# A change to a kernel

A Trainium2 kernel in raw Bass. Each change is traced through the code before it is run; then its result is given, and at the end why.

## The inputs

From the reference program:

~~~python
D_MODEL = 1024
BATCH = 1
SEQ = 256
DEPTH = 1
DEC_BATCH = 8
DEC_SEQ = 1
PAST_LEN = 1024
PAGE_SIZE = 128
HEAD_DIM = 64
NSA_HEADS = 8
NSA_GROUPS = 2
NSA_HPG = NSA_HEADS // NSA_GROUPS
CMP_BLK = 32
CMP_STRIDE = 16
SEL_BLK = 64
N_SEL = 16
WINDOW = 512
MOBA_HEADS = 8
MOBA_BLK = 256
MOBA_TOPK = 3
N_BUCKETS = 32
MAX_DISTANCE = 1024
PEER_HEADS = 8
PEER_N_KEYS = 128
PEER_HALF = 128
PEER_TOPK = 16
N_EXPERTS = PEER_N_KEYS * PEER_N_KEYS
NSA_QB = 64
MOBA_QB = 16
PEER_BLK = 256
DN_ALPHA = (2 * DEPTH) ** 0.25
DN_BETA = (8 * DEPTH) ** -0.25
LN_EPS = 1e-5
NEG = -1e30
SPLIT_SIZES = (NSA_HEADS * HEAD_DIM, 4 * NSA_GROUPS * HEAD_DIM, 2 * NSA_GROUPS * HEAD_DIM,
               3 * NSA_HEADS, MOBA_HEADS * HEAD_DIM, 2 * MOBA_HEADS * HEAD_DIM, 2 * D_MODEL)
N_IN = sum(SPLIT_SIZES)
kernel_name = 'hybrid_nsa_moba_peer_step'
_drawn_inputs = setup_inputs
def setup_inputs(seed: int = 0) -> dict:
    key = jax.random.key(seed)
    ks = jax.random.split(key, 24)
    f32 = jnp.float32
    n_pages = PAST_LEN // PAGE_SIZE
    n_pool = (DEC_BATCH * n_pages * 5) // 4
    win_len = min(WINDOW, PAST_LEN)
    def nrm(k, shape, scale):
        return jax.random.normal(k, shape, f32) * scale
    page_table = jax.random.permutation(ks[5], n_pool)[:DEC_BATCH * n_pages].reshape(DEC_BATCH, n_pages).astype(jnp.int32)
    return {
        'x_prompt': nrm(ks[0], (BATCH, SEQ, D_MODEL), 1.0),
        'x_sample': nrm(ks[1], (DEC_BATCH, DEC_SEQ, D_MODEL), 1.0),
        'cache_nsa': nrm(ks[2], (DEPTH, n_pool, PAGE_SIZE, 4, NSA_GROUPS, HEAD_DIM), 1.0),
        'cache_moba': nrm(ks[3], (DEPTH, n_pool, PAGE_SIZE, 2, MOBA_HEADS, HEAD_DIM), 1.0),
        'state_nsa_win': nrm(ks[4], (DEPTH, DEC_BATCH, win_len, 2, NSA_GROUPS, HEAD_DIM), 1.0),
        'page_table': page_table,
        'w_in': nrm(ks[6], (DEPTH, D_MODEL, N_IN), D_MODEL ** -0.5),
        'nsa_cmp_pe': nrm(ks[7], (DEPTH, 2, CMP_BLK, HEAD_DIM), 0.02),
        'nsa_cmp_w': nrm(ks[8], (DEPTH, 2, CMP_BLK, HEAD_DIM, HEAD_DIM), (CMP_BLK * HEAD_DIM) ** -0.5),
        'w_branch_a': nrm(ks[9], (DEPTH, NSA_HEADS * HEAD_DIM, D_MODEL), (NSA_HEADS * HEAD_DIM) ** -0.5),
        'w_branch_b': nrm(ks[10], (DEPTH, MOBA_HEADS * HEAD_DIM, D_MODEL), (MOBA_HEADS * HEAD_DIM) ** -0.5),
        'w_out': nrm(ks[11], (DEPTH, D_MODEL, D_MODEL), DN_BETA * D_MODEL ** -0.5),
        'ln1_g': 1.0 + nrm(ks[12], (DEPTH, D_MODEL), 0.02),
        'ln1_b': nrm(ks[13], (DEPTH, D_MODEL), 0.02),
        'peer_wq': nrm(ks[14], (DEPTH, D_MODEL, PEER_HEADS * 2 * PEER_HALF), D_MODEL ** -0.5),
        'peer_keys': nrm(ks[15], (DEPTH, PEER_HEADS, 2, PEER_N_KEYS, PEER_HALF), PEER_HALF ** -0.5),
        'peer_u': nrm(ks[16], (DEPTH, N_EXPERTS, D_MODEL), D_MODEL ** -0.5),
        'peer_v': nrm(ks[17], (DEPTH, N_EXPERTS, D_MODEL), DN_BETA),
        'ln2_g': 1.0 + nrm(ks[18], (DEPTH, D_MODEL), 0.02),
        'ln2_b': nrm(ks[19], (DEPTH, D_MODEL), 0.02),
        'rel_bias': nrm(ks[20], (N_BUCKETS, NSA_HEADS + MOBA_HEADS), 0.5),
    }
def setup_inputs(seed=0):
    import zlib
    import numpy as np
    out = dict(_drawn_inputs(seed))
    spreads = {}
    factors = {'nsa_cmp_pe': 3.829, 'ln2_g': 2.91, 'ln2_b': 2.842}
    for name, (base, spread) in spreads.items():
        noise = np.random.default_rng([zlib.crc32(name.encode()), seed]).standard_normal(out[name].shape)
        drawn = base * np.exp(spread * noise) if base else spread * noise
        out[name] = jnp.asarray(drawn.astype(out[name].dtype))
    for name, factor in factors.items():
        out[name] = (out[name] * factor).astype(out[name].dtype)
    return out
~~~

## The kernel

This version passes the check below. Parts that the changes do not touch are left out, as marked.

~~~python
import math
from contextlib import ExitStack
import concourse.bass as bass
from concourse import mybir
F32 = mybir.dt.float32
U32 = mybir.dt.uint32
I32 = mybir.dt.int32
ALU = mybir.AluOpType
ACT = mybir.ActivationFunctionType
AXX = mybir.AxisListType.X
P = 128
D = 1024
KD = D // P
TP = 256
NB = 8
T = TP + NB
HD = 64
# ... lines 18 to 22 left out
NCMP_D = PAST // 16 - 1
# ... lines 24 to 35 left out
W_MRG = W_CONV + 2
W_BRANCH = W_MRG + 16
W_OUT = W_BRANCH + 8
W_Q = W_OUT + 8
NW = W_Q + 16
RING = 8
PGRING = 3
PGW = 640
STRIP = 32
STRIPS = P // STRIP
UNROLL = 2
GROUPS = 8
HEAD_T = 2
SLOTS = 8
# ... lines 50 to 58 stand in the diff
C_HM = C_MASKC + 2
C_GSUM = C_HM + 8
C_SELB = C_GSUM + ROWS
C_IDX = C_SELB + 8
C_DIAG = C_IDX + 16
# ... lines 64 to 74 left out
def ring_slots():
    slots, before, loads, last, count = [], [], [], {}, {}
    for n in range(NW):
# ... lines 78 to 82 left out
        slot = n % RING if n < W_MRG else (n - W_MRG) % PGRING if n < W_BRANCH else (n - W_BRANCH + PGRING) % RING
# ... lines 84 to 87 left out
        last[slot] = n
# ... lines 89 to 91 left out
W_SLOT, W_BEFORE, W_LOADS = ring_slots()
# ... lines 93 to 105 left out
    def loose(self, ins):
        self.off += 1
        ins.then_inc(self.sem, 1)
    def settle(self):
        self.eng.wait_ge(self.sem, self.base + self.off)
    def enter(self, i, per, first=0):
        self.start, self.per = self.base + self.off, per
# ... lines 113 to 116 left out
def hybrid_layer(nc, a):
    ctx = ExitStack()
    with ctx:
# ... lines 120 to 124 left out
        x_n = sb("x_n", [P, 3, D])
# ... lines 126 to 128 left out
        ring = sb("ring", [P, RING, D])
        big = sb("big", [P, 16384])
        pg_r = sb("pg_r", [P, NPG * PGW])
        ps = ctx.enter_context(nc.psum_tensor("ps", [P, 8, 512], F32))
# ... lines 133 to 137 left out
        ident = cst[:, C_ID:C_ID + P]
        feat = feat_r[:, :].rearrange("p (n t) -> p n t", t=T)
        xT = xT_r[:, :].rearrange("p (k t) -> p k t", t=T)
# ... lines 141 to 145 left out
        xT2_flat = feat_r[:, T_KC * T:(T_KC + KD) * T]
        xT2 = xT2_flat.rearrange("p (k t) -> p k t", t=T)
        o_n = big[:, 0:2048].rearrange("p (t h d) -> p t h d", t=2, h=16)
        qz = big[:, 2048:3072].rearrange("p (m r t) -> p m r t", m=2, r=2)
        s_p = big[:, 3072:4608].rearrange("p (r c) -> p r c", r=2)
        pT = big[:, 4608:5376]
# ... lines 152 to 158 stand in the diff
        pw = big[0:ROWS, 2050:2563]
        pc = big[0:ROWS, 2563:2626]
        pTm = big[:, 2626:3138].rearrange("p (g r) -> p g r", r=ROWS)
        pTs = big[:, 3138:3650].rearrange("p (g r) -> p g r", r=ROWS)
        pTw = big[:, 3650:3906].rearrange("p (g r) -> p g r", r=ROWS)
        pTc = big[0:NCMP_D, 3906:3970]
# ... lines 165 to 167 left out
        oT = feat_r[:, 0:KD * T].rearrange("p (k t) -> p k t", t=T)
        kc_dk = sb("kc_dk", [P, NB * NCMP_D])
# ... lines 170 to 177 left out
        stats1 = sb("stats1", [P, 3, 12])
        mean_var = sb("mean_var", [P, 3, 2])
        dev1 = sb("dev1", [P, 2, 3])
        lnT = sb("lnT", [P, 2, KD])
# ... lines 182 to 187 left out
        qbd_a = qa_r[:, :].rearrange("p (b r) -> p b r", b=NB)
        ez = sb("ez", [P, 2 * ROWS + P])
        gz = sb("gz", [24, ROWS])
        pnz = sb("pnz", [NB, 4, 4 * NB])
        scores = feat_r[:, 0:4096]
# ... lines 193 to 202 stand in the diff
        oneh = kv_flat[:, 3088:3344]
        val = kv_flat[:, 3344:3376].rearrange("p (c k) -> p c k", c=2)
        idu = kv_flat[:, 3376:3408].bitcast(U32).rearrange("p (c k) -> p c k", c=2)
        idf = kv_flat[:, 3408:3440].rearrange("p (c k) -> p c k", c=2)
        fpos = kv_flat[:, 3440:3456].bitcast(U32)
        fi = kv_flat[:, 3456:3472].bitcast(U32)
# ... lines 209 to 233 left out
        w_used = sem("w_used")
# ... lines 235 to 252 left out
        od_mm, od_sb, oc_mm, or_sb, od_T, oTd_sb = (
            sem(n) for n in ("od_mm", "od_sb", "oc_mm", "or_sb", "od_T", "oTd_sb"))
        m_sb, mix_sb, ln_in, h_sb, hT_mm, hT_sb = (
            sem(n) for n in ("m_sb", "mix_sb", "ln_in", "h_sb", "hT_mm", "hT_sb"))
        keys_in, q_sb, sc_mm, sc_sb = (sem(n) for n in ("keys_in", "q_sb", "sc_mm", "sc_sb"))
# ... lines 258 to 260 left out
        uv_in = [sem(f"uv_in{i}") for i in range(SLOTS)]
# ... lines 262 to 264 left out
        nrm_sb, csh_sb = sem("nrm_sb"), sem("csh_sb")
        var_sb, std_sb = sem("var_sb"), sem("std_sb")
        mgate_sb, mixt_mm, mixt_sb, kev_sb = (sem(n) for n in ("mgate_sb", "mixt_mm", "mixt_sb", "kev_sb"))
# ... lines 268 to 272 left out
        brt_mm, m0_sb, out0_mm = (sem(n) for n in ("brt_mm", "m0_sb", "out0_mm"))
        q0_mm, q0_sb, sc0_mm, sc0_sb = (sem(n) for n in ("q0_mm", "q0_sb", "sc0_mm", "sc0_sb"))
        wo_in, lnT_in = [sem("wo_in0"), sem("wo_in1")], sem("lnT_in")
        out_w, out_kv, out_y = sem("out_w"), sem("out_kv"), sem("out_y")
        dve_own, pool_own, act_own = sem("dve_own"), sem("pool_own"), sem("act_own")
# ... lines 278 to 284 left out
        def load_values(eng, places, b):
            if b == 0:
                for half in range(2):
                    eng.wait_ge(kv_used[half], NB)
# ... lines 289 to 298 left out
        def _(sp):
            sp.dma_start(xT_r[:, :], a["xT"]).then_inc(xT_in, 16)
            def weight(n):
                if W_BEFORE[n] is not None:
                    sp.wait_ge(w_used, W_BEFORE[n] + 1)
                sp.dma_start(ring[:, W_SLOT[n], :], a["wall"][n]).then_inc(w_in[W_SLOT[n]], 16)
# ... lines 305 to 308 left out
            with sp.Fori(1, turns) as it:
                for j in range(RING):
                    sp.wait_ge(w_used, it * RING + (j + 1 - RING))
# ... lines 312 to 316 left out
            sp.wait_ge(w_used, W_CONV)
# ... lines 318 to 324 left out
            for half in range(2):
                if half == 0:
                    load_chunk(0, 0, 0, 0, None)
                    sp.dma_start(a["win_sample"][:, 0:511, :], a["win_state"][:, 1:512, :]).then_inc(out_w, 16)
                    sp.wait_ge(w_used, W_MRG)
# ... lines 330 to 336 left out
            sp.dma_start(xT2_flat, a["xT"]).then_inc(xT_in, 16)
# ... lines 338 to 345 left out
                        weight(W_MRG + i + PGRING)
            def load_out(c):
                sp.dma_start(w_out[c], a["wall"][W_OUT + 4 * c:W_OUT + 4 * c + 4].rearrange("n p k -> p n k")).then_inc(wo_in[c], 16)
            sp.wait_ge(od_mm, NB - 1)
# ... lines 350 to 358 stand in the diff
            sp.dma_start(lnT[:, :, :], a["ln1_T"]).then_inc(lnT_in, 16)
            for c in range(2):
                sp.dma_start(keysT[c], a["keysT"][:, 8 * c:8 * c + 8, :]).then_inc(keys_in, 16)
            for n in range(W_Q, W_Q + 2):
                weight(n)
            for i, nm in enumerate(("ln1_g", "ln1_b", "ln2_g", "ln2_b")):
                sp.dma_start(ln_rows[:, i, :], a[nm].broadcast_to([P, D])).then_inc(ln_in, 16)
# ... lines 366 to 368 left out
            sp.dma_start(h_scr, x_n[0:NB, 2, :]).then_inc(hs_out, 16)
            sp.wait_ge(hs_out, 16)
            sp.dma_start(h_rep, h_scr.unsqueeze(1).broadcast_to([NB, TOPK, D])).then_inc(hrep_in, 16)
            sp.wait_ge(sc_sb, 32)
# ... lines 373 to 385 left out
            sp.dma_start(a["y_prompt"][0:P, :], x_n[:, 0, :]).then_inc(out_y, 16)
            sp.wait_ge(y_sb, 2)
            sp.dma_start(a["y_prompt"][P:TP, :], x_n[:, 1, :]).then_inc(out_y, 16)
            sp.wait_ge(y_sb, 3)
            sp.dma_start(a["y_sample"], x_n[0:NB, 2, :]).then_inc(out_y, 16)
            sp.wait_ge(out_y, 48)
            sp.wait_ge(out_w, 16)
            sp.wait_ge(out_kv, 16 * 9)
        @block.gpsimd
        def _(pool):
# ... lines 396 to 402 left out
            pool.wait_ge(w_used, W_MRG)
# ... lines 404 to 408 left out
            def stage_q(j, first):
                for m, tile in ((0, T_QA), (1, T_QB)):
                    done = (qza_sb, qzb_sb)[m]
                    if not first:
                        pool.wait_ge(qk_mm, j * 4 + (m - 1))
                    for r in range(2):
                        pool.tensor_copy(qz[r * HD:(r + 1) * HD, m:m + 1, r, :],
                                         feat[r * HD:(r + 1) * HD, bass.ds(j + tile, 1), 0:TP]).then_inc(done, 1)
# ... lines 417 to 437 left out
            def fetch_turn(turn, half, idx_ap):
                zero = isinstance(turn, int) and turn == 0
                pool.tensor_copy(idx_r[:, half, :], idx_ap).then_inc(idx_st, 1)
                pool.wait_ge(idx_st, turn + 1)
                pool.sem_inc(idx_go, 1)
                for g in range(TURN_G):
                    if not zero:
                        pool.wait_ge(v_used, turn * SLOTS + (UNROLL * (g + 1) - SLOTS))
# ... lines 446 to 453 stand in the diff
                pool.wait_ge(e_sb, found(tt, h))
                pool.sem_inc(idx_go, 1)
                for i in range(HEAD_T):
                    fetch_turn(h * HEAD_T + (TURN0[tt] + i), i, eidx[:, tt, bass.ds(h * TOPK + i * SLOTS, SLOTS)])
# ... lines 458 to 464 left out
        def _(act):
            act.sem_inc(proj_sb, 2)
            act.wait_ge(pt_in, 16)
            with act.Fori(0, T_MRG // 2) as i:
                for j in range(2):
                    load_segment(act, i * 2 + (NB * NPG - 2 * (T_MRG // 2) + j), cta_in)
                    act.wait_ge(w_used, i * 2 + (j + 1))
                    nc.scalar.copy(feat[:, bass.ds(i * 2 + j, 1), :], ps[:, j:j + 1, 0:T]).then_inc(proj_sb, 1)
            act.wait_ge(w_used, T_MRG)
            nc.scalar.copy(feat[:, T_GATE, :], ps[:, 0, 0:T]).then_inc(proj_sb, 1)
# ... lines 475 to 481 left out
            for g in range(1, 12, 2):
# ... lines 483 to 487 left out
                nc.scalar.copy(dst, src if g < 8 else src[0:NB]).then_inc(kvt_a, 1)
            act.wait_ge(kvt_a, 6)
            act.wait_ge(kvt_v, 6)
            for tt in range(2):
                r = slice(tt * P, (tt + 1) * P)
                for nm, lo, hi in (("nsa_prompt", 0, 4), ("win_prompt", 4, 6), ("moba_prompt", 6, 14)):
                    act.dma_start(a[nm][r, :].rearrange("p (n c) -> p n c", c=P), kv_n[:, tt, lo:hi, :]).then_inc(out_kv, 16)
            act.dma_start(a["nsa_sample"].rearrange("p (n c) -> p n c", c=P), smp_n[:, 0:4, :]).then_inc(out_kv, 16)
            act.dma_start(a["moba_sample"].rearrange("p (n c) -> p n c", c=P), smp_n[:, 6:14, :]).then_inc(out_kv, 16)
            act.dma_start(a["win_sample"][:, 511, :].rearrange("p (n c) -> p n c", c=P), smp_n[:, 4:6, :]).then_inc(out_kv, 16)
            own = Chain(act, act_own)
            for c in range(2):
                act.wait_ge(w_used, W_CONV + c + 1)
                for g in range(2):
                    src, dst = slice((1 - g) * HD, (2 - g) * HD), slice(g * HD, (g + 1) * HD)
                    lo = 1 - g
                    nc.scalar.copy(other_p[dst, c, :], ps[src, 1 + c, 18 * g + lo:18 * g + lo + 17]).then_inc(csh_sb, 1)
# ... lines 505 to 519 left out
            def turn(u, s):
# ... lines 521 to 523 left out
                nc.scalar.copy(pT[0:rows, 0:n], ps[0:rows, 2, 0:n]).then_inc(pt_a, 1)
# ... lines 525 to 533 left out
            def merge_copy(i):
                n = W_MRG + i
                act.wait_ge(w_used, n + 1)
                if i < MRG_AHEAD:
                    nc.scalar.copy(feat[:, T_MRG + i, :], ps[:, MRG_BANK[i], 0:T]).then_inc(proj_sb, 1)
                else:
                    nc.scalar.activation(feat[:, T_MRG + i, :], ps[:, MRG_BANK[i], 0:T], ACT.Sigmoid).then_inc(proj_sb, 1)
            done = 0
# ... lines 542 to 555 left out
            def deviation(n):
                tt = n
                r = P if tt < 2 else NB
                act.wait_ge(var_sb, n + 3)
                nc.scalar.sqrt(stats[0:r, 15:16], stats[0:r, 14:15]).then_inc(std_sb, 1)
# ... lines 561 to 568 stand in the diff
            act.wait_ge(lnT_in, 16)
            features(0)
            def first_features(n):
                act.wait_ge(q0_mm, n + 1)
                if n >= 2:
                    act.wait_ge(sc0_mm, n - 1)
# ... lines 575 to 591 stand in the diff
                    act.wait_ge(sc_mm, n - 1)
                nc.scalar.copy(qT2[:, n % 2, P:T], ps[:, n % 2, P:T]).then_inc(q_sb, 1)
            def other_scores(n):
                act.wait_ge(sc_mm, n + 1)
                nc.scalar.copy(scores[:, 2048 + n * P:2048 + (n + 1) * P], ps[:, 2 + n % 2, P:2 * P]).then_inc(sc_sb, 1)
                nc.scalar.copy(scores_s[0:NB, n * P:(n + 1) * P], ps[0:NB, 2 + n % 2, 2 * P:3 * P]).then_inc(sc_sb, 1)
# ... lines 598 to 602 left out
            def weights(g, q, weight_of, sample=False):
                act.wait_ge(dot_sb, g * UNROLL + UNROLL)
                nc.scalar.activation(gel[:, q, :], dots[:, q, :], ACT.Gelu).then_inc(gel_sb, 1)
                if not (isinstance(g, int) and g < GROUPS):
                    act.wait_ge(v_used, g * UNROLL + (UNROLL - GROUPS * UNROLL))
# ... lines 608 to 614 left out
            def head_group(tt, h, q):
# ... lines 616 to 622 left out
                weights(h * GROUPS + (TURN_G * TURN0[tt] + q), q,
                        lambda s: gk[:, tt, bass.ds(h * TOPK + (q * UNROLL + s), 1)])
            def heads(tt, lo, hi):
                with act.Fori(lo, hi) as h:
                    own.enter(h, GROUPS * UNROLL, lo)
# ... lines 628 to 643 stand in the diff
                    other_features(OTHERS_AT[g - 1])
                if g - 2 in FIRST_AT:
# ... lines 646 to 656 stand in the diff
                head_group(0, 7, q)
            for q in range(GROUPS):
                head_group(1, 0, q)
            deviation(0)
            heads(1, 1, 7)
            for q in range(GROUPS):
# ... lines 663 to 669 left out
        def _(pe):
            mm, tp = nc.tensor.matmul, nc.tensor.transpose
            pe.wait_ge(xT_in, 16)
            def proj_body(it, tiles):
                for j in range(tiles):
# ... lines 675 to 678 left out
                    last.then_inc(w_used, 1)
# ... lines 680 to 704 left out
            for c in range(2):
                n = W_CONV + c
                pe.wait_ge(w_in[W_SLOT[n]], 16 * W_LOADS[n])
# ... lines 708 to 715 left out
                last.then_inc(w_used, 1)
# ... lines 717 to 727 left out
            def scores(u, j, s):
# ... lines 729 to 735 left out
                bank = 0
# ... lines 737 to 779 left out
            def decode_scores(c):
                half, b = divmod(c, NB)
# ... lines 782 to 791 left out
                at = b // 4 * STRIP
                mm(ps[at:at + STRIP, (6, 5)[half], :], qbd_a[:, b, at:at + STRIP], chunk[:, :, 512:640], start=b % 4 == 0, stop=b % 4 == 3,
                   tile_position=(0, at)).then_inc(kv_used[c % 2], 1)
# ... lines 795 to 819 left out
            mm(ps[0:ROWS, 4, 72:75], gz[:, :], cst[0:24, C_B24:C_B24 + 3], start=True, stop=True).then_inc(sd_mm, 1)
# ... lines 821 to 824 left out
            def merge_gate(i):
                n = W_MRG + i
                pe.wait_ge(w_in[W_SLOT[n]], 16 * W_LOADS[n])
# ... lines 828 to 833 left out
                last.then_inc(w_used, 1)
            pe.wait_ge(oT_v, 1)
            pe.wait_ge(imp_rd, 1)
            mm(ps[0:ROWS, 2, 0:NCMP_D], cst[0:ROWS, C_GSUM:C_GSUM + ROWS], pc, start=True, stop=True).then_inc(imp_mm, 1)
# ... lines 838 to 848 left out
            mm(ps[0:NB, 6, 328:344], cst[0:ROWS, C_SELB:C_SELB + 8], small[0:ROWS, 72:88], start=True, stop=True).then_inc(pnew_mm, 1)
            tp(ps[0:NCMP_D, 6, 256:320], pc, cst[0:ROWS, 0:ROWS]).then_inc(pdt_mm, 1)
# ... lines 851 to 854 left out
            def add_own(b):
                pe.wait_ge(od_sb, b + 1)
                mm(ps[0:4 * NB, 2, 0:P], cst[:, C_ZJ + 28 - 4 * b:C_ZJ + 60 - 4 * b], sel_n[:, b % 2, :], start=b == 0, stop=b == NB - 1)
                mm(ps[0:NB, 3, :], cst[:, C_ZE + 7 - b:C_ZE + 15 - b], sel_m[:, b % 2, :], start=b == 0, stop=b == NB - 1).then_inc(oc_mm, 1)
# ... lines 859 to 863 left out
            for b in range(NB):
# ... lines 865 to 886 left out
                mm(on, pTc[:, rb], vc_dn[:, b, :], start=False, stop=True).then_inc(od_mm, 1)
                if b:
                    add_own(b - 1)
                for i in MRG_BEHIND[b]:
                    merge_gate(i)
# ... lines 892 to 902 stand in the diff
            for n in range(8):
                w = W_BRANCH + n
# ... lines 905 to 911 stand in the diff
                last = tp(ps[:, 2, 288 + j * NB:288 + (j + 1) * NB], own_m[:, j * P:(j + 1) * P], ident[0:NB, 0:NB])
            last.then_inc(od_T, 1)
            pe.wait_ge(m0_sb, 8)
            for c in range(2):
                pe.wait_ge(wo_in[c], 16)
                for k in range(KD):
                    last = mm(ps[:, c, :], mT[:, k, first], w_out[c][:, :, k * P:(k + 1) * P], start=(k == 0), stop=(k == KD - 1))
                last.then_inc(out0_mm, 1)
            def rows_to_features(tt):
                r = P if tt < 2 else NB
                pe.wait_ge(nrm_sb, tt + 1)
# ... lines 923 to 929 stand in the diff
                for k in range(KD):
                    last = mm(ps[:, n % 2, cols], ring[:, W_SLOT[w], k * P:(k + 1) * P], xT[:, k, cols], start=(k == 0), stop=(k == KD - 1))
                last.then_inc(done, 1)
            def keys_of(n):
                return keysT[n // 8][:, n % 8, :]
            def first_query(n):
                w = W_Q + n
                pe.wait_ge(w_in[W_SLOT[w]], 16 * W_LOADS[w])
                if n >= 2:
                    pe.wait_ge(q0_sb, n - 1)
                features_times(n, first, q0_mm)
            def first_keys(n):
                pe.wait_ge(q0_sb, n + 1)
                if n >= 2:
# ... lines 944 to 968 stand in the diff
                if n >= 2:
# ... lines 970 to 976 stand in the diff
                    pe.wait_ge(mixt_sb, n - 1)
                for k in range(KD):
                    last = mm(ps[:, n % 2, others], w_out[n // 4][:, n % 4, k * P:(k + 1) * P], mT[:, k, others], start=(k == 0), stop=(k == KD - 1))
# ... lines 980 to 986 stand in the diff
                if n == 0:
                    pe.wait_ge(hT_sb, 3 * KD)
                if n >= 2:
                    pe.wait_ge(q_sb, n - 1)
                features_times(n, others, w_used)
            def other_keys(n):
                pe.wait_ge(q_sb, n + 1)
                if n >= 2:
                    pe.wait_ge(sc_sb, 2 * (n - 1))
# ... lines 996 to 1005 left out
            def add_rows(tt, h, q):
                for s in range(UNROLL):
                    slot = (q % TURN_G) * UNROLL + s
                    pe.wait_ge(diag_sb, h * TOPK + (SLOTS * TURN0[tt] + q * UNROLL + s + 1))
                    stop = isinstance(h, int) and s == UNROLL - 1 and (tt == 2 and q == TURN_G - 1 or h == 7 and q == GROUPS - 1)
                    for c in range(2):
                        row = uv_rows[:, slot, D + c * 512:D + (c + 1) * 512]
                        if tt < 2:
                            last = mm(ps[:, 4 + 2 * tt + c, :], diag[:, q, s, :], row, start=False, stop=stop)
                        else:
                            last = mm(ps[0:NB, c, :], diag[:, q, s, 0:NB], row, start=False, stop=stop)
                    last.then_inc(v_used, 1)
            pe.wait_ge(h_sb, 1)
# ... lines 1019 to 1035 stand in the diff
            pe.wait_ge(q0_sb, 16)
            pe.wait_ge(q_sb, 16)
            residual(2)
            for tt, lo in ((0, ITEM_HEADS), (1, 0)):
                with pe.Fori(lo, 7) as h:
                    for q in range(GROUPS):
# ... lines 1042 to 1047 left out
        def _(dve):
            own = Chain(dve, dve_own)
            v = nc.vector
            TT, TS, STT = v.tensor_tensor, v.tensor_scalar, v.scalar_tensor_tensor
# ... lines 1052 to 1079 left out
            for c in range(2):
                dve.wait_ge(csh_sb, 4 * (c + 1))
                half = [slice(g * HD, (g + 1) * HD) for g in range(2)]
# ... lines 1083 to 1085 left out
                for g in range(2):
                    dst = (kc_dk[:, :], vc_dT)[c].rearrange("p (b n) -> p b n", b=NB)
                    STT(dst[half[g]], ps[half[g], 4 + 2 * c + g, :].rearrange("p (b n) -> p b n", b=NB)[:, :, g:g + NCMP_D],
                        kc_p[half[g], c, 16:17], other[half[g], c, :, :], ALU.add, ALU.add).then_inc(comp_sb, 1)
# ... lines 1090 to 1098 left out
            def add_bias(u, j, s):
# ... lines 1100 to 1102 left out
                bank, b = 0, s % 2
# ... lines 1104 to 1123 left out
            def weigh(u, j, s):
# ... lines 1125 to 1148 left out
                else:
                    own(TT(o_part[:, :].rearrange("p (t r d) -> p t r d", t=2, r=2), src, wb, ALU.mult))
                    TT(out, out, o_part[:, :].rearrange("p (t r d) -> p t r d", t=2, r=2), ALU.add).then_inc(o_sb, 1)
            def key_half(half):
                dve.wait_ge(kv_used[1], 4 * (half + 1))
# ... lines 1154 to 1256 left out
            def own_columns(b):
                dve.wait_ge(od_mm, b + 1)
# ... lines 1259 to 1266 left out
            own.loose(v.tensor_copy(own_n, ps[0:4 * NB, 2, 0:P]))
            own.loose(v.tensor_copy(own_m, ps[0:NB, 3, :]))
            own.settle()
            v.engine_nop().then_inc(or_sb, 1)
            dve.wait_ge(mgate_sb, 1)
# ... lines 1272 to 1279 stand in the diff
                own(TT(mT[:, n, cols], mT[:, n, cols], mtmp[:, cols], ALU.add))
# ... lines 1281 to 1287 stand in the diff
            own.settle()
            v.engine_nop().then_inc(oTd_sb, 1)
# ... lines 1290 to 1296 stand in the diff
                half = slice(c * 512, (c + 1) * 512)
                dve.wait_ge(out0_mm, c + 1)
                own(STT(x_n[:, 0, half], x_n[:, 0, half], ALPHA, ps[:, c, :], ALU.mult, ALU.add))
                own.loose(v.bn_stats(stats1[:, 0, 6 * c:6 * c + 6], x_n[:, 0, half]))
            own.settle()
            own(v.bn_aggr(mean_var[:, 0, :], stats1[:, 0, :].rearrange("p (a b) -> p a b", a=2)))
            TS(dev1[:, 1, 0:1], mean_var[:, 0, 1:2], EPS, None, ALU.add).then_inc(var_sb, 1)
            gate_sum_others(0, 1)
# ... lines 1305 to 1311 stand in the diff
                    cols = slice(n * P, (n + 1) * P)
                    own.loose(STT(x_n[:, 1, cols], x_n[:, 1, cols], ALPHA, ps[:, 2 + n % 2, P:2 * P], ALU.mult, ALU.add))
# ... lines 1314 to 1336 stand in the diff
                own(TT(x_n[0:r, tt, :], x_n[0:r, tt, :], ln_rows[0:r, 1, :], ALU.add))
                dve.sem_inc(h_sb, 1)
            norms = [2]
            def layer_norm(tt, g, done, src=None):
# ... lines 1341 to 1347 left out
                TS(stats[0:r, 14:15], stats[0:r, 13:14], EPS, None, ALU.add).then_inc(var_sb, 1)
                dve.wait_ge(std_sb, norms[0] + 1)
# ... lines 1350 to 1353 left out
                TT(xr, xr, ln_rows[0:r, g + 1, :], ALU.add).then_inc(done, 1)
            def find(tt, h, part):
# ... lines 1356 to 1359 left out
                def largest(k):
# ... lines 1361 to 1364 left out
                    carry()
                    for i in halves:
                        own.loose(v.max_index(idu[0:r, i, k:k + 8], val[0:r, i, k:k + 8], rest[0:r, i, :]))
                    own.settle()
# ... lines 1369 to 1374 stand in the diff
                    carry()
                    for i in halves:
                        own.loose(v.match_replace(rest[0:r, i, :], val[0:r, i, 0:8], rest[0:r, i, :], -3.0e38))
                    own.settle()
                elif part == 1:
# ... lines 1380 to 1411 left out
            def normalise(tt, h, count):
                r, c = (P, 0) if tt < 2 else (ROWS_S, 1)
                dve.wait_ge(gexp_sb, count)
                own(v.reciprocal(gsum[0:r, c:c + 1], gsum[0:r, c:c + 1]))
                own(TS(gk[0:r, tt, bass.ds(h * TOPK, TOPK)], bexp[0:r, c, :], gsum[0:r, c:c + 1], None, ALU.mult))
                dve.sem_inc(nm_sb, 1)
            def dot(g, q, turn, hrow):
                if not (isinstance(g, int) and g < GROUPS):
                    dve.wait_ge(gel_sb, g + (1 - GROUPS))
                for s in range(UNROLL):
                    slot = (q % TURN_G) * UNROLL + s
                    dve.wait_ge(uv_in[slot], turn * 16 + 16)
                    v.tensor_tensor_reduce(out=uv_rows[:, slot, 0:D], in0=uv_rows[:, slot, 0:D], in1=hrow, scale=1.0, scalar=0.0,
                                           op0=ALU.mult, op1=ALU.add, accum_out=dots[:, q, s:s + 1]).then_inc(dot_sb, 1)
            def head(tt, h, before, after, scored={}):
                for q in range(GROUPS):
# ... lines 1428 to 1437 stand in the diff
                        if (h, q) == (2, 4):
                            layer_rows(2)
                    for job in before.get(q, ()):
                        find(*job)
                    dot(h * GROUPS + (TURN_G * TURN0[tt] + q), q, h * HEAD_T + (TURN0[tt] + q // TURN_G), x_n[:, tt, :])
                    for job in after.get(q, ()):
                        normalise(*job)
            def steady(tt, h):
                head(tt, h, {0: [(tt, h + 1, 2)], 1: [(tt, h + 1, 3)], 6: [(tt, h + 2, 0)], 7: [(tt, h + 2, 1)]},
                     {6: [(tt, h + 1, h + (NH + 3) if tt else h + 2)]}, {} if tt else {6: h * 2 + 6})
            def heads(tt, lo, hi, per):
                with dve.Fori(lo, hi) as h:
                    own.enter(h, per, lo)
                    steady(tt, h)
                own.leave(hi - lo)
# ... lines 1453 to 1475 stand in the diff
            head(0, 7, {0: [(1, 0, 2)], 1: [(1, 0, 3)], 2: [(2, 0, 0)], 3: [(2, 0, 1)], 4: [(2, 0, 2)], 5: [(2, 0, 3)],
                        6: [(1, 1, 0)], 7: [(1, 1, 1)]}, {6: [(1, 0, NH + 1)], 7: [(2, 0, FOUND_S)]})
            at = own.base + own.off
            steady(1, 0)
            per = own.base + own.off - at
# ... lines 1481 to 1530 left out
def kernel(**inputs):
# ... lines 1532 to 1537 left out
    cols = lambda lo, n: w[:, lo:lo + n]
# ... lines 1539 to 1548 left out
    branch = np.concatenate([wa, i["w_branch_b"][0]], axis=0)
    wall = np.concatenate([tiles(w_feat)[:T_MRG], conv.reshape(2, P, D), tiles(w_feat)[T_MRG:], tiles(branch), tiles(i["w_out"][0]), tiles(i["peer_wq"][0])], axis=0)
# ... lines 1551 to 1602 left out
~~~

## The check

Each version is built for the chip and then run in the instruction-level simulator with its race detector on. The run must end, and the outputs must be finite and agree with the reference within bounds. A version can fail by a data race, a semaphore race, a deadlock, NaN or inf, wrong values, a read of memory that it has not written, or a refusal by the build. The simulator fills memory that was never written with NaN and refuses most reads of bytes that still belong to an earlier tile. The race detector takes semaphore waits and drains, with what follows from them, as order. Queue order serves between TensorE's matmuls and transposes, except in the row-tile case below; on another engine it does not order a compute instruction's write after an earlier compute instruction's read, whatever the distance. It also counts as data races, when nothing orders them, two engines on one PSUM bank and 32-partition quadrant, reads included; two matmuls from different row tiles of one tiling mode into one bank and quadrant; and two Pool instructions in which different Q7 cores both read or both write the same 16 partitions, the cores being counted from each operand's start partition. A wait on an engine's compute instruction covers its earlier compute instructions. Most reads of SBUF or PSUM bytes last written under another tensor's name are refused, padding included.

## Change 1, to the kernel above

~~~diff
--- before.py
+++ after.py
@@ -50,9 +50,10 @@
 TURN_G = SLOTS // UNROLL
 TURN0 = (0, P // 8, P // 4)
 TURNS = P // 4 + 1
-FIRST_AT = {15: 8, 16: 9, 19: 10, 20: 11, 23: 12, 24: 13, 25: 14, 26: 15}
-OTHERS_AT = {11: 0, 12: 1, 13: 2, 14: 3, 17: 4, 18: 5, 21: 6, 22: 7, **{19 + n: n for n in range(8, 16)}}
-ITEM_HEADS = 5
+FIRST_AT = {2: 4, 3: 5, 8: 6, 10: 7, 19: 8, 20: 9, 22: 10, 25: 11, 28: 12, 30: 13, 33: 14, 36: 15}
+OTHERS_AT = {16: 0, 17: 1, 18: 2, 21: 3, 24: 4, 26: 5, 29: 6, 32: 7, 35: 8, 37: 9, 38: 10, 40: 11, 41: 12, 42: 13, 44: 14, 45: 15}
+ITEM_HEADS = 6
+BRANCH_BANK = (4, 6, 2, 4, 6, 2, 0, 4)
 C_ID = 0
 C_ONE = C_ID + P
 C_MASKC = C_ONE + P
@@ -152,7 +153,7 @@
         biasd = big[:, 5376:7426].rearrange("p (m k) -> p m k", m=2)
         win_v = big[:, 8192:12288].rearrange("p (b c d) -> p b c d", b=NB, c=4)
         win_k = big[:, 12288:16384].rearrange("p (b k) -> p b k", b=NB)
-        w_out = [big[:, at:at + 4 * D].rearrange("p (n k) -> p n k", n=4) for at in (12288, 8192)]
+        w_out = [big[:, at:at + 4 * D].rearrange("p (n k) -> p n k", n=4) for at in (8192, 12288)]
         pm = big[:, 0:1025]
         psl = big[0:ROWS, 1025:2050]
         half0 = pg_r[:, 4096:5120].rearrange("p (n k) -> p n k", k=512)
@@ -193,10 +194,11 @@
         scores_s = feat_r[:, 6144:8192]
         keysT = (feat_r[:, 16 * T:16 * T + D].rearrange("p (n k) -> p n k", n=8), pg_r[:, 4096:5120].rearrange("p (n k) -> p n k", n=8))
         h_rep = feat_r[:, 8192:9216]
+        early = xT[:, :, P:2 * P]
         kv_flat = kv_n[:, :, :, :].rearrange("p t n c -> p (t n c)")
         diag = kv_flat[:, 0:2048].rearrange("p (g s k) -> p g s k", g=GROUPS, s=UNROLL)
         mtmp = kv_flat[:, 1256:1256 + T]
-        mixT = kv_flat[:, 1520:1520 + 2 * T].rearrange("p (r t) -> p r t", r=2)
+        mixT = kc_dk[:, 0:2 * (T - P)].rearrange("p (r t) -> p r t", r=2)
         qT2 = kv_flat[:, 2048:2048 + 2 * T].rearrange("p (r t) -> p r t", r=2)
         rest = kv_flat[:, 2576:2832].rearrange("p (c k) -> p c k", c=2)
         cand = kv_flat[:, 2832:3088]
@@ -350,9 +352,9 @@
             for n in range(W_BRANCH, W_OUT):
                 weight(n)
             sp.wait_ge(win_mm, 1)
+            load_out(1)
+            sp.wait_ge(od_mm, NB)
             load_out(0)
-            sp.wait_ge(od_mm, NB)
-            load_out(1)
             sp.wait_ge(out_kv, 16 * 9)
             sp.dma_start(x_n[:, 0:2, :], a["x_prompt"].rearrange("(t p) d -> p t d", p=P)).then_inc(x_in, 16)
             sp.dma_start(x_n[0:NB, 2, :], a["x_sample"]).then_inc(x_in, 16)
@@ -446,8 +448,8 @@
                         pool.sem_inc(idx_go, 1)
                     for s in range(UNROLL):
                         slot = g * UNROLL + s
-                        if zero and slot == SLOTS // 2:
-                            pool.wait_ge(w_used, W_Q)
+                        if zero and slot in (4, 6):
+                            pool.wait_ge(w_used, W_OUT + 4 * (slot // 2 - 1))
                         off = bass.IndirectOffsetOnAxis(ap=idx_r[:, half, slot:slot + 1], axis=0)
                         pool.indirect_dma_start(uv_rows[:, slot, :], None, a["peer_uv"], off).then_inc(uv_in[slot], 16)
             def rows_of_head(tt, h):
@@ -561,8 +563,8 @@
             def features(tt):
                 act.wait_ge(hT_mm, tt + 1)
                 r = P if tt < 2 else NB
-                for k in range(KD):
-                    nc.scalar.activation(xT[:, k, tt * P:tt * P + r], ps[:, (2, 6, 0)[tt] + k // 4, (k % 4) * P:(k % 4) * P + r], ACT.Identity,
+                for k in range(KD if tt else KD // 2):
+                    nc.scalar.activation(xT[:, k, tt * P:tt * P + r], ps[:, (0, 6, 0)[tt] + k // 4, (k % 4) * P:(k % 4) * P + r], ACT.Identity,
                                          bias=lnT[:, 1, k:k + 1], scale=lnT[:, 0, k:k + 1]).then_inc(hT_sb, 1)
             act.wait_ge(var_sb, 1)
             nc.scalar.sqrt(dev1[:, 0, 0:1], dev1[:, 1, 0:1]).then_inc(std_sb, 1)
@@ -575,17 +577,8 @@
                 nc.scalar.copy(qT2[:, n % 2, 0:P], ps[:, n % 2, 0:P]).then_inc(q0_sb, 1)
             def first_scores(n):
                 act.wait_ge(sc0_mm, n + 1)
-                at = rest[:, n, :] if n < 2 else scores[:, n * P:(n + 1) * P]
+                at = rest[:, n, :] if n < 2 else early[:, n, :] if n < 8 else scores[:, n * P:(n + 1) * P]
                 nc.scalar.copy(at, ps[:, 2 + n % 2, 0:P]).then_inc(sc0_sb, 1)
-            first_features(0)
-            first_features(1)
-            first_scores(0)
-            first_scores(1)
-            first_features(2)
-            for n in range(3, 8):
-                first_features(n)
-                first_scores(n - 1)
-            first_scores(7)
             def other_features(n):
                 act.wait_ge(w_used, W_Q + n + 1)
                 if n >= 2:
@@ -628,16 +621,28 @@
                     for q in range(GROUPS):
                         head_group(tt, h, q)
                 own.leave(hi - lo)
+            first_features(0)
+            first_features(1)
+            first_scores(0)
+            first_scores(1)
+            first_features(2)
+            first_features(3)
             expert_exps(1, 0)
-            act.wait_ge(out_kv, 16 * 9)
-            for n in range(8):
+            first_scores(2)
+            first_scores(3)
+            def mix_features(n):
                 act.wait_ge(w_used, W_OUT + n + 1)
                 if n >= 2:
                     act.wait_ge(mixt_mm, n - 1)
-                nc.scalar.copy(mixT[:, n % 2, P:T], ps[:, n % 2, P:T]).then_inc(mixt_sb, 1)
-            act.wait_ge(mixt_mm, 8)
+                nc.scalar.copy(mixT[:, n % 2, :], ps[:, n % 2, P:T]).then_inc(mixt_sb, 1)
+            act.wait_ge(out_kv, 16 * 9)
+            for n in range(6):
+                mix_features(n)
             for g in range(ITEM_HEADS * GROUPS):
                 head_group(0, *divmod(g, GROUPS))
+                if g == 0:
+                    mix_features(6)
+                    mix_features(7)
                 if g - 1 in FIRST_AT:
                     first_features(FIRST_AT[g - 1])
                 if g - 1 in OTHERS_AT:
@@ -646,11 +651,12 @@
                     first_scores(FIRST_AT[g - 2])
                 if g - 2 in OTHERS_AT:
                     other_scores(OTHERS_AT[g - 2])
-                if g == GROUPS:
+                if g == GROUPS + 3:
                     act.wait_ge(var_sb, 2)
                     nc.scalar.sqrt(dev1[:, 0, 1:3], dev1[:, 1, 1:3]).then_inc(std_sb, 1)
-                if g == GROUPS + 2:
+                if g == GROUPS + 6:
                     features(1)
+                if g == GROUPS + 7:
                     features(2)
             heads(0, ITEM_HEADS, 7)
             for q in range(GROUPS):
@@ -892,11 +898,11 @@
             add_own(NB - 1)
             pe.wait_ge(od_sb, NB)
             pe.wait_ge(proj_sb, T_MRG + 2 + 16)
-            def branch(n, cols, done):
+            def branch(n, cols, bank, done):
                 w = W_BRANCH + n
                 for m in range(2):
                     for k in range(4):
-                        last = mm(ps[:, 4 + 2 * (n % 2) + m, cols], ring[:, W_SLOT[w], (m * 4 + k) * P:(m * 4 + k + 1) * P], oT[:, m * 4 + k, cols],
+                        last = mm(ps[:, bank + m, cols], ring[:, W_SLOT[w], (m * 4 + k) * P:(m * 4 + k + 1) * P], oT[:, m * 4 + k, cols],
                                   start=(k == 0), stop=(k == 3))
                 last.then_inc(done, 1)
             first, others = slice(0, P), slice(P, T)
@@ -905,7 +911,7 @@
                 pe.wait_ge(w_in[W_SLOT[w]], 16 * W_LOADS[w])
                 if n >= 2:
                     pe.wait_ge(m0_sb, n - 1)
-                branch(n, first, brt_mm)
+                branch(n, first, 4 + 2 * (n % 2), brt_mm)
             pe.wait_ge(or_sb, 1)
             tp(ps[:, 2, 256:256 + 4 * NB], own_n, ident[0:4 * NB, 0:4 * NB])
             for j in range(NPAIR):
@@ -923,7 +929,7 @@
                 for half in range(2):
                     for i in range(4):
                         k = half * 4 + i
-                        last = tp(ps[:, (2, 6, 0)[tt] + half, i * P:i * P + r], x_n[0:r, tt, k * P:(k + 1) * P], ident[0:r, 0:r])
+                        last = tp(ps[:, (0, 6, 0)[tt] + half, i * P:i * P + r], x_n[0:r, tt, k * P:(k + 1) * P], ident[0:r, 0:r])
                 last.then_inc(hT_mm, 1)
             def features_times(n, cols, done):
                 w = W_Q + n
@@ -944,25 +950,33 @@
                     pe.wait_ge(sc0_sb, n - 1)
                 mm(ps[:, 2 + n % 2, first], qT2[:, n % 2, first], keys_of(n), start=True, stop=True).then_inc(sc0_mm, 1)
             pe.wait_ge(oTd_sb, 1)
-            for n in range(8):
-                if n >= 2:
-                    pe.wait_ge(m_sb, n - 1)
-                branch(n, others, w_used)
-                if n == 2:
-                    rows_to_features(0)
-                if n == 5:
-                    pe.wait_ge(hT_sb, KD)
-                    first_query(0)
-                    first_query(1)
-                if n == 6:
-                    pe.wait_ge(keys_in, 32)
-                    first_keys(0)
-                    first_keys(1)
-            for n in range(2, 8):
-                first_query(n)
-                if n > 2:
-                    first_keys(n - 1)
-            first_keys(7)
+            def other_branch(n):
+                if n in (3, 4, 7):
+                    pe.wait_ge(m_sb, n - 2 if n < 7 else 4)
+                branch(n, others, BRANCH_BANK[n], w_used)
+            other_branch(0)
+            other_branch(1)
+            rows_to_features(0)
+            other_branch(2)
+            pe.wait_ge(hT_sb, KD)
+            first_query(0)
+            first_query(1)
+            pe.wait_ge(keys_in, 32)
+            pe.wait_ge(m_sb, 3)
+            first_keys(0)
+            first_keys(1)
+            other_branch(3)
+            other_branch(4)
+            pe.wait_ge(sc0_sb, 2)
+            other_branch(5)
+            first_query(2)
+            first_query(3)
+            pe.wait_ge(q0_sb, 4)
+            other_branch(6)
+            other_branch(7)
+            pe.wait_ge(m_sb, 6)
+            first_keys(2)
+            first_keys(3)
             pe.wait_ge(m_sb, 8)
             def mix_rows(n):
                 pe.wait_ge(mixt_sb, n + 1)
@@ -970,7 +984,7 @@
                     pe.wait_ge(mix_sb, n - 1)
                 for tt in (1, 2):
                     r = P if tt < 2 else NB
-                    last = tp(ps[0:r, 2 + n % 2, tt * P:(tt + 1) * P], mixT[:, n % 2, tt * P:tt * P + r], ident)
+                    last = tp(ps[0:r, 2 + n % 2, tt * P:(tt + 1) * P], mixT[:, n % 2, (tt - 1) * P:(tt - 1) * P + r], ident)
                 last.then_inc(mixt_mm, 1)
             for n in range(8):
                 if n >= 2:
@@ -980,7 +994,6 @@
                 last.then_inc(w_used, 1)
                 if n:
                     mix_rows(n - 1)
-            mix_rows(7)
             def other_query(n):
                 w = W_Q + n
                 pe.wait_ge(w_in[W_SLOT[w]], 16 * W_LOADS[w])
@@ -1019,17 +1032,25 @@
             residual(0)
             for g in range(ITEM_HEADS * GROUPS):
                 add_rows(0, *divmod(g, GROUPS))
-                if g == GROUPS + 1:
+                if g == 0:
+                    mix_rows(7)
+                if g == 3:
                     pe.wait_ge(mix_sb, 8)
+                if g == GROUPS + 5:
                     rows_to_features(1)
+                if g == GROUPS + 6:
                     rows_to_features(2)
                 if g - 1 in FIRST_AT:
+                    pe.wait_ge(sc_sb, 2 * sum(at < g - 1 for at in OTHERS_AT))
                     first_keys(FIRST_AT[g - 1])
                 if g - 1 in OTHERS_AT:
+                    pe.wait_ge(sc0_sb, 4 + sum(at < g - 1 for at in FIRST_AT))
                     other_keys(OTHERS_AT[g - 1])
                 if g in FIRST_AT:
+                    pe.wait_ge(q_sb, sum(at < g for at in OTHERS_AT))
                     first_query(FIRST_AT[g])
                 if g in OTHERS_AT:
+                    pe.wait_ge(q0_sb, 4 + sum(at < g for at in FIRST_AT))
                     other_query(OTHERS_AT[g])
             pe.wait_ge(h_sb, 3)
             residual(1)
@@ -1272,8 +1293,7 @@
             dve.wait_ge(proj_sb, T_MRG + 2 + 16)
             dve.wait_ge(out_kv, 16 * 9)
             first, others = slice(0, P), slice(P, T)
-            def gate_sum(n, cols, done):
-                bank = 4 + 2 * (n % 2)
+            def gate_sum(n, cols, bank, done):
                 own.loose(TT(mT[:, n, cols], ps[:, bank, cols], feat[:, T_MRG + n, cols], ALU.mult))
                 own.loose(TT(mtmp[:, cols], ps[:, bank + 1, cols], feat[:, T_MRG + 8 + n, cols], ALU.mult))
                 own.settle()
@@ -1281,7 +1301,7 @@
                 dve.sem_inc(done, 1)
             for n in range(8):
                 dve.wait_ge(brt_mm, n + 1)
-                gate_sum(n, first, m0_sb)
+                gate_sum(n, first, 4 + 2 * (n % 2), m0_sb)
             dve.wait_ge(od_T, 1)
             own.loose(v.tensor_copy(oT[:, 0:4, TP:T], ps[:, 2, 256:256 + 4 * NB].rearrange("p (b k) -> p k b", k=4)))
             own.loose(v.tensor_copy(oT[:, 4:8, TP:T], ps[:, 2, 288:288 + 4 * NB].rearrange("p (k b) -> p k b", b=NB)))
@@ -1290,7 +1310,7 @@
             def gate_sum_others(lo, hi):
                 for n in range(lo, hi):
                     dve.wait_ge(w_used, W_BRANCH + n + 1)
-                    gate_sum(n, others, m_sb)
+                    gate_sum(n, others, BRANCH_BANK[n], m_sb)
             own(v.memset(mean_var[:, :, :], 1.0))
             dve.wait_ge(x_in, 32)
             for c in range(2):
@@ -1305,7 +1325,12 @@
             dve.wait_ge(std_sb, 1)
             own(v.reciprocal(dev1[:, 1, 0:1], dev1[:, 0, 0:1]))
             TS(x_n[:, 0, :], x_n[:, 0, :], mean_var[:, 0, 0:1], dev1[:, 1, 0:1], ALU.subtract, ALU.mult).then_inc(nrm_sb, 1)
-            gate_sum_others(1, 8)
+            gate_sum_others(1, 2)
+            dve.wait_ge(lnT_in, 16)
+            dve.wait_ge(hT_mm, 1)
+            for k in range(KD // 2, KD):
+                TS(xT[:, k, 0:P], ps[:, 1, (k % 4) * P:(k % 4 + 1) * P], lnT[:, 0, k:k + 1], lnT[:, 1, k:k + 1], ALU.mult, ALU.add).then_inc(hT_sb, 1)
+            gate_sum_others(2, 3)
             def mix_others(lo, hi):
                 for n in range(lo, hi):
                     dve.wait_ge(mixt_mm, n + 1)
@@ -1314,23 +1339,23 @@
                     own.loose(STT(x_n[0:NB, 2, cols], x_n[0:NB, 2, cols], ALPHA, ps[0:NB, 2 + n % 2, 2 * P:3 * P], ALU.mult, ALU.add))
                     own.settle()
                     dve.sem_inc(mix_sb, 1)
-            def other_stats():
-                for tt in (1, 2):
-                    r = P if tt < 2 else NB
-                    for half in range(2):
-                        own.loose(v.bn_stats(stats1[0:r, tt, 6 * half:6 * half + 6], x_n[0:r, tt, half * 512:(half + 1) * 512]))
+            def row_stats(tt):
+                r = P if tt < 2 else NB
+                for half in range(2):
+                    own.loose(v.bn_stats(stats1[0:r, tt, 6 * half:6 * half + 6], x_n[0:r, tt, half * 512:(half + 1) * 512]))
                 own.settle()
+            def other_variances():
                 for tt in (1, 2):
                     r = P if tt < 2 else NB
                     own.loose(v.bn_aggr(mean_var[0:r, tt, :], stats1[0:r, tt, :].rearrange("p (a b) -> p a b", a=2)))
                 own.settle()
                 TS(dev1[:, 1, 1:3], mean_var[:, 1:3, 1], EPS, None, ALU.add).then_inc(var_sb, 1)
-            def norm_others():
-                dve.wait_ge(std_sb, 2)
-                own(v.reciprocal(dev1[:, 1, 1:3], dev1[:, 0, 1:3]))
-                for tt in (1, 2):
-                    r = P if tt < 2 else NB
-                    TS(x_n[0:r, tt, :], x_n[0:r, tt, :], mean_var[0:r, tt, 0:1], dev1[0:r, 1, tt:tt + 1], ALU.subtract, ALU.mult).then_inc(nrm_sb, 1)
+            def norm_rows(tt):
+                if tt == 1:
+                    dve.wait_ge(std_sb, 2)
+                    own(v.reciprocal(dev1[:, 1, 1:3], dev1[:, 0, 1:3]))
+                r = P if tt < 2 else NB
+                TS(x_n[0:r, tt, :], x_n[0:r, tt, :], mean_var[0:r, tt, 0:1], dev1[0:r, 1, tt:tt + 1], ALU.subtract, ALU.mult).then_inc(nrm_sb, 1)
             def layer_rows(tt):
                 r = P if tt < 2 else NB
                 own(TT(x_n[0:r, tt, :], x_n[0:r, tt, :], ln_rows[0:r, 0, :], ALU.mult))
@@ -1369,6 +1394,8 @@
                 if part == 0:
                     if tt == 2:
                         own(v.tensor_copy(rest[0:r, :, :].rearrange("p c k -> p (c k)"), scores_s[0:r, 0:256]))
+                    elif tt == 0 and isinstance(h, int) and 1 <= h < 4:
+                        own(v.tensor_copy(rest[0:r, :, :], early[0:r, 2 * h:2 * h + 2, :]))
                     elif tt or not isinstance(h, int) or h:
                         own(v.tensor_copy(rest[0:r, :, :].rearrange("p c k -> p (c k)"), scores[0:r, bass.ds(h * 256 + tt * 2048, 256)]))
                     largest(0)
@@ -1428,10 +1455,15 @@
                     if q in scored:
                         dve.wait_ge(sc0_sb, scored[q])
                     if tt == 0 and isinstance(h, int):
-                        if (h, q) == (1, 0):
-                            other_stats()
-                        if (h, q) == (1, 1):
-                            norm_others()
+                        if (h, q) == (1, 2):
+                            row_stats(1)
+                        if (h, q) == (1, 3):
+                            row_stats(2)
+                            other_variances()
+                        if (h, q) == (1, 4):
+                            norm_rows(1)
+                        if (h, q) == (1, 5):
+                            norm_rows(2)
                         if (h, q) == (2, 3):
                             dve.wait_ge(hT_mm, 3)
                             layer_rows(1)
@@ -1453,23 +1485,39 @@
             dve.wait_ge(sc0_sb, 2)
             for part in range(4):
                 find(0, 0, part)
+            gate_sum_others(3, 8)
             own(TS(alpha_id, ident, ALPHA, None, ALU.mult))
             dve.wait_ge(ln_in, 64)
             dve.wait_ge(hT_mm, 1)
             layer_rows(0)
             normalise(0, 0, 1)
-            mix_others(0, 2)
             dve.wait_ge(sc0_sb, 4)
             find(0, 1, 0)
-            mix_others(2, 5)
+            mix_others(0, 2)
+            dot(0, 0, 0, x_n[:, 0, :])
+            mix_others(2, 4)
             find(0, 1, 1)
-            mix_others(5, 8)
+            dot(1, 1, 0, x_n[:, 0, :])
+            mix_others(4, 6)
+            find(0, 1, 2)
+            dot(2, 2, 0, x_n[:, 0, :])
+            mix_others(6, 8)
+            dot(3, 3, 0, x_n[:, 0, :])
+            find(0, 1, 3)
+            dot(4, 4, 1, x_n[:, 0, :])
+            dot(5, 5, 1, x_n[:, 0, :])
+            normalise(0, 1, 2)
+            dve.wait_ge(sc0_sb, 6)
+            find(0, 2, 0)
+            dot(6, 6, 1, x_n[:, 0, :])
+            find(0, 2, 1)
+            dot(7, 7, 1, x_n[:, 0, :])
+            steady(0, 1)
+            head(0, 2, {0: [(0, 3, 2)], 1: [(0, 3, 3)], 7: [(0, 4, 0), (0, 4, 1)]}, {6: [(0, 3, 4)]}, {7: 10})
             at = own.base + own.off
-            steady(0, 0)
+            steady(0, 3)
             per = own.base + own.off - at
-            steady(0, 1)
-            steady(0, 2)
-            heads(0, 3, 6, per)
+            heads(0, 4, 6, per)
             dve.wait_ge(sc_sb, 32)
             head(0, 6, {0: [(0, 7, 2)], 1: [(0, 7, 3)], 6: [(1, 0, 0)], 7: [(1, 0, 1)]}, {6: [(0, 7, NH)]})
             dve.wait_ge(ss_in, 16)
~~~

### Trace

1. The hunks in order.
   - Schedule tables: `FIRST_AT` (n=4..15), `OTHERS_AT` (0..15), `ITEM_HEADS` 6, `BRANCH_BANK`.
   - `w_out[0]` and `w_out[1]` exchange places (8192, 12288).
   - `early` is a view of xT columns 128..255. `mixT` moves to `kc_dk`.
   - SP loads half 1 first. Pool waits at slots 4 and 6.
   - ACT: `features(0)` takes 4 tiles, banks are (0,6,0), scores 2..7 go to `early`, and mix copies move.
   - PE: other branches, first queries and keys are rescheduled, `mix_rows(7)` moves, and count waits are added.
   - DVE: half of the features, split statistics, and a prologue with eight dots.

2. `mixT`. `kc_dk` has NB*NCMP_D = 8*63 = 504 columns and the view takes 2*136 = 272. For tt=1 the slice is 0:128, for tt=2 128:136. The ACT copy writes all 136 columns from `ps[:, n % 2, P:T]`, so the transposes read written bytes of that tensor. The first write waits for `w_used` W_OUT+1, a late PE instruction behind the decode score matmuls. Reuse waits for `mixt_mm` n-1. The removed `act.wait_ge(mixt_mm, 8)` guarded diag (0:2048 of kv_flat) against the old place at 1520, which is gone. `mtmp` (1256:1520) still overlaps diag, but `gate_sum_others(3, 8)` precedes dot 0, and ACT writes diag after a dot.

3. `w_out`. The first load still fills 12288 after `win_mm` and the second 8192 after `od_mm` NB, so the bytes keep their guards. Each half has its own `wo_in[c]`. If `uv_rows` lies over big at 2048 columns a slot, slots 4,5 are 8192:12288, the half used by n=0..3, and the wait is W_OUT+4*(2-1) = W_OUT+4. Slot 6 waits for W_OUT+8. Both match; the `uv_rows` line is left out.

4. PSUM, first part. `other_branch(0)` and `(1)` write banks 4-7 after `oTd_sb`, which follows all `m0_sb` reads. `rows_to_features(0)` writes banks 0,1 after `nrm_sb` 1, and DVE's out0 reads precede that. `other_branch(2)` takes 2,3, whose bank-2 copies precede `oTd_sb`. ACT reads bank 0 and DVE bank 1 while DVE's gate sums read 4-7, so engines stay apart. `hT_sb` 8 is 4+4 from two engines. Could other increments meet it? The next come at group 14, so all eight are needed. `first_query(0)` then owns bank 0.

5. PSUM, second part.
   - `first_keys(0)` in bank 2 waits for `m_sb` 3, so gate sum 2 has read 2,3.
   - Branch 3 in 4,5 waits for `m_sb` 1. Branch 4 in 6,7 waits for `m_sb` 2.
   - Branch 5 in 2,3 comes after `sc0_sb` 2.
   - Branch 6 in 0,1 comes after `q0_sb` 4. Branch 7 in 4,5 waits for `m_sb` 4.
   - `first_keys(2)` waits for `m_sb` 6. The mix matmuls in 0,1 wait for `m_sb` 8.
   - `mix_rows(0)` in bank 2 waits for `mixt_sb` 1, and ACT issues that copy after `first_scores(2)` and `(3)`.
   Every reuse has a completion wait.

6. Ring weights. Branch n and query n share slot (n+3)%8. Queries 0,1 come after branches 0..2, queries 2,3 after branch 5. Query 8 at group 19 needs other query 0 at 16; 9 at 20 needs 17; 10 at 22 needs 18; 11 at 25 needs 21; 12 at 28 needs 24; 15 at 36 needs 32. All are in order. The SP lines that load W_Q+2 onward are left out.

7. Does the prologue lock? ACT does mix copies 0..5; copy 5 needs `mixt_mm` 4, so `mix_rows(3)`, so `mix_sb` 2, which `mix_others(0, 2)` gives before dot 0. Dot 0 needs only gathered slots 0,1. ACT then runs group 0 and copies 6,7; copy 7 needs `mixt_mm` 6 and so `mix_sb` 4, given after dot 0. PE's `mix_rows(6)` needs `mix_sb` 5, after dot 1. `mix_rows(7)` follows `add_rows` of group 0 and needs `mix_sb` 6, and its transposes release `mix_others(6, 8)`. Dot 2 needs W_OUT+4 and dot 3 W_OUT+8, both passed. `expert_exps(1, 0)` on ACT precedes `first_scores(2)`, but it needs only find(0,0), which DVE runs after `sc0_sb` 2. Nothing closes a cycle here.

8. `normalise(0, 1, 2)` now stands after dot 5, where the steady form has it after dot 6. If ACT's exponentials for the next head stood after group 6's dot wait, this would lock. The body of `head_group` is left out, so this stays open.

9. `early`. Scores 2..7 fit KD=8 tiles. Head 1 reads 2,3 after `sc0_sb` 4. Head 2 reads 4,5 after `sc0_sb` 6: query 5 at group 3, keys at 4, copy at ACT group 5, which needs only dot 5, issued before. Head 3 reads 6,7 in head 1 q=6 after `sc0_sb` 8: copy 7 at group 12, fine. `features(1)` overwrites these columns after ACT group 14, which waits for dot 14; DVE issues `find(0, 3, 0)` before that dot, so the wait covers the read. Scores 8..15 land at 1024:2048 of feat_r, over `oT`, long after the last branch. The place of `mT` is left out. Scores at 2048 and up come after group 16, when the mix is over.

10. Statistics. Variances precede dot 11; ACT takes the root after group 11; DVE needs `std_sb` 2 at group 12. `rows_to_features(1)` at 13 needs `nrm_sb` 2, `(2)` at 14 needs 3. The latter writes banks 0,1: query 7's copy was at ACT group 11, covered by the later diag wait if ACT makes diag, as `weights` suggests. `features(2)` reads them at 15, and `other_query(0)` at 16 waits for `hT_sb` 24 = 8+8+8. `layer_rows(1)` at group 19 waits for `hT_mm` 3.

11. Interleaved stream. PE group 20: `first_keys(8)` waits for `sc_sb` 2*3 = 6, the copy of other score 2 at ACT group 20, needing keys from PE group 19. PE group 22: `other_keys(3)` waits for `sc0_sb` 4+6 = 10, ACT group 22 with keys from PE 21. Query 10 at 22 waits for `q_sb` 4, made at ACT 22 from the query of PE 21. The last: other query 15 at 45, keys 46, scores 47, inside 48 groups. `sc_sb` 32 is reached before head 6. The two key sets are disjoint.

12. DVE waits later. Head 2 q=7 wants `sc0_sb` 10, the copy at ACT 22, dot 22 done. Head 3 q=6 (group 30) wants 12, copy 11 at 27. Head 4 wants 14 at 38, copy 13 at 32. Head 5 wants 16 at 46, copy 15 at 38. `per` is measured on `steady(0, 3)`, whose find of head 5 takes the same scores branch as the loop, so the chain counts match.

13. Accumulators. `residual(0)` in banks 4,5 waits for `h_sb` 1, which follows all gate sums. Banks 6,7 serve `rows_to_features(1)` before `residual(1)`. `first_keys(4)` at group 3 comes after the `mix_sb` 8 wait in that group, so DVE has left bank 2.

14. No fault follows from the printed lines. The riskiest new access is `features(1)` over `early`; dot 14, issued after `find(0, 3, 0)`, closes it. The open point is the hidden place of ACT's exponentials against the earlier `normalise`, a possible deadlock. The forecast is a pass.

Verdict before the run: it passes the check (chance of passing: 77 in 100).

### Result

The version passed the check. It also gave the right result on a Trainium2 chip.

## Why change 1 passed

A near version failed with a data race:

~~~text
PsumBankConflict: PSUM bank conflict (core 0): PE WRITE(ps) and the earlier DVE READ(ps) both use PSUM bank 2, partitions 0-31, and nothing orders them: the earlier instruction is DVE instruction #420 and engine PE is only synchronized with DVE instructions through #418.
[cut]
~~~

From that version to this one:

~~~diff
--- before.py
+++ after.py
@@ -51,5 +51,5 @@
 TURN0 = (0, P // 8, P // 4)
 TURNS = P // 4 + 1
-FIRST_AT = {1: 4, 2: 5, 8: 6, 10: 7, 19: 8, 20: 9, 22: 10, 25: 11, 28: 12, 30: 13, 33: 14, 36: 15}
+FIRST_AT = {2: 4, 3: 5, 8: 6, 10: 7, 19: 8, 20: 9, 22: 10, 25: 11, 28: 12, 30: 13, 33: 14, 36: 15}
 OTHERS_AT = {16: 0, 17: 1, 18: 2, 21: 3, 24: 4, 26: 5, 29: 6, 32: 7, 35: 8, 37: 9, 38: 10, 40: 11, 41: 12, 42: 13, 44: 14, 45: 15}
 ITEM_HEADS = 6
@@ -1035,4 +1035,6 @@
                 if g == 0:
                     mix_rows(7)
+                if g == 3:
+                    pe.wait_ge(mix_sb, 8)
                 if g == GROUPS + 5:
                     rows_to_features(1)
@@ -1504,10 +1506,10 @@
             find(0, 1, 3)
             dot(4, 4, 1, x_n[:, 0, :])
+            dot(5, 5, 1, x_n[:, 0, :])
+            normalise(0, 1, 2)
             dve.wait_ge(sc0_sb, 6)
             find(0, 2, 0)
-            dot(5, 5, 1, x_n[:, 0, :])
-            normalise(0, 1, 2)
+            dot(6, 6, 1, x_n[:, 0, :])
             find(0, 2, 1)
-            dot(6, 6, 1, x_n[:, 0, :])
             dot(7, 7, 1, x_n[:, 0, :])
             steady(0, 1)
~~~

The tightest place is PSUM bank 2 where query keys take it over from the mix. `mix_rows(6)` transposes into bank 2, and `mix_others(6, 8)` reads it on DVE, stage 6 in bank 2 and stage 7 in bank 3. `first_keys(4)` then writes bank 2. `mix_rows(7)` waits only for `mix_sb` 6, that is stages 0..5.

The near version had `FIRST_AT = {1: 4, ...}`, so these keys came at group 2. The `diag_sb` wait there reaches back to dot 2, which DVE issues before `mix_others(6, 8)`. So nothing ordered the stage 6 reads. The message says the same: PE write, earlier DVE read #420, synchronized only through #418. Likely #420 is one of stage 6's two reads; the message does not name it.

Here the keys come at group 3, after `pe.wait_ge(mix_sb, 8)`. Likely that group's `diag_sb` wait also covers it, since dot 3 follows `mix_others(6, 8)`; ACT's diag lines are left out.

Moving query 5 to group 3 puts its score copy after ACT's group 5, which needs dot 5. So `dot(5, 5, ...)` now precedes `dve.wait_ge(sc0_sb, 6)`; the old order would likely lock (not run).

The deciding rule, that two engines on one bank and quadrant need an order, is in the check, the message and the Trainium skill's PSUM page.

The trace in hindsight. The forecast was right. Step 13 decided it: `first_keys(4)` at group 3 stands after the `mix_sb` 8 wait, the very pair the near version lost. Step 9 found the companion order, with copy 5 at ACT group 5 needing only dot 5. Step 14 ranked `features(1)` over `early` as riskiest, while the near run points to bank 2. In step 10 bank 1 is closed by a printed line, `first_keys(7)` waiting for `q0_sb` 8 at group 11, rather than by ACT's diag. Steps 3 (`uv_rows`), 6 (SP loads), 7 (`expert_exps`), 8 (`head_group`), 9 (`mT`) and 13 (`residual`) rested partly on left-out lines. The result settles step 8's doubt: the earlier `normalise` does not lock.

To carry over. When matmuls are moved earlier in an interleaved PE and DVE schedule, find the last other-engine read of each target PSUM bank, and check that the PE wait in force at the new group reaches past that read; then check that any wait on the moved work still follows the dots that the work needs.
